# A change to a kernel

A Trainium2 kernel in Tile. Each change is traced through the code before it is run; then its result is given, and at the end why.

## The inputs

From the reference program:

~~~python
D_MODEL = 1024
BATCH = 1
SEQ = 2048
DEPTH = 1
DEC_BATCH = 8
DEC_SEQ = 4
PAST_LEN = 16384
PAGE_SIZE = 128
HEAD_DIM = 64
MIX_WIDTH = D_MODEL
GROUP_WIDTH = MIX_WIDTH // 4
H_A = GROUP_WIDTH // HEAD_DIM
DK_A = HEAD_DIM
DV_A = HEAD_DIM
H_B = GROUP_WIDTH // HEAD_DIM
P_B = HEAD_DIM
N_B = 64
G_B = 2
H_C = GROUP_WIDTH // HEAD_DIM
DK_C = HEAD_DIM
DV_C = HEAD_DIM
H_D = GROUP_WIDTH // HEAD_DIM
DK_D = HEAD_DIM
DV_D = HEAD_DIM
CONV_K = 4
CHUNK = 64
D_FF = 4 * D_MODEL
EPS = 1e-6
NEG = -1e30
DEEPNORM_ALPHA = (2 * DEPTH) ** 0.25
DEEPNORM_BETA = (8 * DEPTH) ** -0.25
QK_A = H_A * DK_A
W_A = H_A * DV_A
CONV_A_CH = 2 * QK_A + W_A
W_B = H_B * P_B
CONV_B_CH = W_B + 2 * G_B * N_B
QK_C = H_C * DK_C
W_C = H_C * DV_C
QK_D = H_D * DK_D
W_D = H_D * DV_D
MIX_OUT = W_A + W_B + W_C + W_D
IN_SIZES = (CONV_A_CH, W_A, H_A, H_A,
            W_B, CONV_B_CH, H_B,
            QK_C, QK_C, W_C, W_C,
            QK_D, QK_D, W_D, W_D, H_D, H_D)
IN_DIM = sum(IN_SIZES)
~~~

The reference program's inputs, by name, type and shape:

~~~text
x_prompt: float32 [1, 2048, 1024]
x_sample: float32 [8, 4, 1024]
state_a_conv: float32 [1, 8, 3, 768]
state_a_ssm: float32 [1, 8, 4, 64, 64]
state_b_conv: float32 [1, 8, 3, 512]
state_b_ssm: float32 [1, 8, 4, 64, 64]
state_c_ssm: float32 [1, 8, 4, 64, 64]
state_d_cmem: float32 [1, 8, 4, 64, 64]
state_d_nvec: float32 [1, 8, 4, 64]
state_d_mstab: float32 [1, 8, 4]
emb_ln_g: float32 [1024]
emb_ln_b: float32 [1024]
lb_logits_c: float32 [1, 256]
w_in: float32 [1, 1024, 3860]
conv_a_w: float32 [1, 4, 768]
conv_a_b: float32 [1, 768]
a_log_a: float32 [1, 4]
dt_bias_a: float32 [1, 4]
norm_a_g: float32 [1, 256]
conv_b_w: float32 [1, 4, 512]
conv_b_b: float32 [1, 512]
a_log_b: float32 [1, 4]
dt_bias_b: float32 [1, 4]
d_skip_b: float32 [1, 4]
norm_b_g: float32 [1, 256]
norm_c_g: float32 [1, 256]
i_bias_d: float32 [1, 4]
f_bias_d: float32 [1, 4]
norm_d_g: float32 [1, 256]
w_out: float32 [1, 1024, 1024]
ln1_g: float32 [1, 1024]
ln1_b: float32 [1, 1024]
w_up: float32 [1, 1024, 4096]
w_down: float32 [1, 4096, 1024]
ln2_g: float32 [1, 1024]
ln2_b: float32 [1, 1024]
~~~

## The kernel

This version passes the check below. Parts that the changes do not touch are left out, as marked.

~~~python
from collections import deque
from contextlib import ExitStack
import numpy as np
import concourse.bass as bass
import concourse.tile as tile
from concourse import mybir
from concourse._compat import with_exitstack
F32 = mybir.dt.float32
F32R = mybir.dt.float32r
I32 = mybir.dt.int32
U32 = mybir.dt.uint32
AF = mybir.ActivationFunctionType
ALU = mybir.AluOpType
AX = mybir.AxisListType
PSUM = bass.MemoryType.PSUM
DRAM = bass.MemoryType.DRAM
D = 1024
NB = 4
TB = 512
ND = 32
NTM = TB + ND
CPB = TB // 128
FFB = 8
EPS = 1e-6
ALPHA = 2.0 ** 0.25
NEG = -1e30
BIG = 1e30
FDEC = 1
NG = 45
EARLY_P = 6
EARLY_W = 1
RATES = {"ma": 0.7, "mb": 0.85}
PUNITS = ([("rows", "", 0, 0)] + [("copy", "C", i, i) for i in range(2)] + [("copy", "C", i, 6 + i) for i in range(2)]
          + [("copy", "D", i, i) for i in range(6)] + [("cf", "C", i, 0) for i in range(2)]
          + [("conv", "A", i, i) for i in range(6)] + [("gate", "A", i, 6 + i) for i in range(2)]
          + [("conv", "B", i, i) for i in range(4)] + [("gate", "B", i, 4 + i) for i in range(2)]
          + [("gate", "C", i, 8 + i) for i in range(2)] + [("gate", "D", i, 6 + i) for i in range(2)])
NPU = len(PUNITS)
PCOL = {}
def _pcols():
    n = 0
    for name, k in (("cAw", 24), ("cAb", 6), ("cBw", 16), ("cBb", 4), ("nA", 2), ("nB", 2), ("nC", 2), ("nD", 2),
                    ("dsk", 2), ("lbl", 2), ("eg", 8), ("eb", 8), ("l1g", 8), ("l1b", 8),
                    ("gbias", 1), ("alog", 1), ("ibias", 1)):
        PCOL[name] = n
        n += k
    return n
NPAR = _pcols()
CCOL = {}
def _ccols():
    n = 0
    for name, k in (("ident", 128), ("cmask", 128), ("nlm1", 128), ("lmt", 6 * 64), ("lmc", 6 * 64),
                    ("bones", 128), ("ones", 128), ("hsel", 2), ("sgn", 1), ("dmask", 32), ("rmask", 32),
                    ("mb", 128), ("mj", 8)):
        CCOL[name] = n
        n += k
    return n
NCON = _ccols()
def _consts():
    c = np.zeros((128, NCON), np.float32)
    i = np.arange(128)
    def put(name, a, rows=128):
        c[:rows, CCOL[name]:CCOL[name] + a.shape[1]] = a
    put("ident", np.eye(128))
    put("cmask", np.where(i[:, None] <= i[None, :], 0.0, NEG))
    put("nlm1", -((i[:, None] // 2 == i[None, :] // 2) & (i[:, None] % 2 == 0) & (i[None, :] % 2 == 1)).astype(np.float32))
    lmt, lmc = [], []
    for s in (2, 4, 8, 16, 32, 64):
        first = i[(i // s) % 2 == 0]
        lmt.append((i[:, None] // (2 * s) == first[None, :] // (2 * s)) & ((i[:, None] // s) % 2 == 1))
    for s in (1, 2, 4, 8, 16, 32):
        sec = i[(i // s) % 2 == 1]
        lmc.append((i[:, None] // (2 * s) == sec[None, :] // (2 * s)) & ((i[:, None] // s) % 2 == 0))
    put("lmt", np.concatenate(lmt, 1))
    put("lmc", np.concatenate(lmc, 1))
    put("bones", (i[:, None] // 64 == i[None, :] // 64))
    put("ones", np.ones((128, 128)))
    put("hsel", np.stack([i < 64, i >= 64], 1))
    put("sgn", np.where(i < 8, 1.0, -1.0)[:, None])
    j = np.arange(32)
    put("dmask", np.where((j[:, None] // 4 == j[None, :] // 4) & (j[:, None] <= j[None, :]), 0.0, NEG), 32)
    put("rmask", np.broadcast_to((j % 4 != 0)[None, :], (128, 32)))
    mb = np.zeros((128, 4, 32), np.float32)
    mj = np.zeros((32, 4, 2), np.float32)
    for b2 in range(4):
        for par in range(2):
            mb[64 * par:64 * par + 64, b2] = (j // 4 == 2 * b2 + par)
            mj[:, b2, par] = (j // 4 == 2 * b2 + par)
    put("mb", mb.reshape(128, 128))
    put("mj", mj.reshape(32, 8), 32)
    return c
class _Run:
    def __init__(self):
        self.evac = []
        self.streams = {}
        self.credit = {}
    def add(self, name, gen):
        self.streams.setdefault(name, deque()).append(gen)
    def start(self, g):
        if self._adv(g):
            self.evac.append(g)
    @staticmethod
    def _adv(g):
        try:
            next(g)
            return True
        except StopIteration:
            return False
    def tick(self, fast=False):
        self.evac = [g for g in list(self.evac) if self._adv(g)]
        for name, q in self.streams.items():
            c = self.credit.get(name, 0.0) + (1.0 if fast else RATES.get(name, 1.0))
            if c >= 1.0:
                c -= 1.0
                if q and not self._adv(q[0]):
                    q.popleft()
            self.credit[name] = c
    def later(self, n, fn):
        def g():
            for _ in range(n):
                yield
            fn()
        self.start(g())
    def until(self, cond):
        n = 0
        while not cond():
            self.tick(True)
            n += 1
            assert n < 20000
def _stagger(gens, gap):
    live, todo, n = [], deque(gens), 0
    while live or todo:
        if todo and n % gap == 0:
            live.append(todo.popleft())
        nxt = []
        for g in live:
            if _Run._adv(g):
                nxt.append(g)
        live = nxt
        n += 1
        yield
@with_exitstack
def kernel_body(ctx: ExitStack, tc: tile.TileContext, t):
    nc = tc.nc
    R = _Run()
    cst = ctx.enter_context(tc.tile_pool(name="cst", bufs=1))
    sb1 = ctx.enter_context(tc.tile_pool(name="sb1", bufs=1))
    sb2 = ctx.enter_context(tc.tile_pool(name="sb2", bufs=2))
    sb3 = ctx.enter_context(tc.tile_pool(name="sb3", bufs=3))
    gp = ctx.enter_context(tc.tile_pool(name="gp", bufs=NG))
    sb4 = ctx.enter_context(tc.tile_pool(name="sb4", bufs=4))
    a2p = ctx.enter_context(tc.tile_pool(name="a2p", bufs=6))
    a1p = ctx.enter_context(tc.tile_pool(name="a1p", bufs=7))
    b2p = ctx.enter_context(tc.tile_pool(name="b2p", bufs=3))
    b1p = ctx.enter_context(tc.tile_pool(name="b1p", bufs=12))
    psd = ctx.enter_context(tc.tile_pool(name="psd", bufs=4, space=PSUM))
    psa = ctx.enter_context(tc.tile_pool(name="psa", bufs=2, space=PSUM))
    psb = ctx.enter_context(tc.tile_pool(name="psb", bufs=2, space=PSUM))
    drp = ctx.enter_context(tc.tile_pool(name="drp", bufs=1, space=DRAM))
    V, S, G, T = nc.vector, nc.scalar, nc.gpsimd, nc.tensor
    mult, add, sub = ALU.mult, ALU.add, ALU.subtract
    vmax, vmin = ALU.max, ALU.min
    def dma(out, in_):
        nc.sync.dma_start(out=out, in_=in_)
    def A(out, in_, func, scale=1.0, bias=0.0):
        S.activation(out=out, in_=in_, func=func, scale=scale, bias=bias)
    def ln(out, in_, scale=1.0, bias=0.0):
        A(out, in_, AF.Ln, scale, bias)
    def ex(out, in_, scale=1.0, bias=0.0):
        A(out, in_, AF.Exp, scale, bias)
    def cp(out, in_, scale=1.0):
        A(out, in_, AF.Copy if scale == 1.0 else AF.Identity, scale)
    def tt(out, a, b, op, eng=None):
        (eng or V).tensor_tensor(out=out, in0=a, in1=b, op=op)
    def ts(out, a, s1, op0, s2=None, op1=None, eng=None):
        if op1 is None:
            (eng or V).tensor_scalar(out=out, in0=a, scalar1=s1, scalar2=None, op0=op0)
        else:
            (eng or V).tensor_scalar(out=out, in0=a, scalar1=s1, scalar2=s2, op0=op0, op1=op1)
    def stt(out, a, s, b, op0, op1):
        V.scalar_tensor_tensor(out=out, in0=a, scalar=s, in1=b, op0=op0, op1=op1)
    def bcf(ap, n):
        a = ap.unsqueeze(len(ap.shape))
        return a.to_broadcast(list(ap.shape) + [n])
    def bc1(ap, n):
        a = ap.unsqueeze(1)
        return a.to_broadcast([ap.shape[0], n] + list(ap.shape[1:]))
    def mm(out, lhsT, rhs, start=True, stop=True):
        T.matmul(out, lhsT=lhsT, rhs=rhs, start=start, stop=stop)
    def g2(dt=F32):
        return gp.tile([128, NTM], dt, tag="g", name="g")
    def _sub(pool, tag, width):
        def f(*shape):
            n = 1
            for x in shape:
                n *= x
            x = pool.tile([128, width], F32, tag=tag, name=tag)[:, 0:n]
            if len(shape) == 2:
                x = x.rearrange("p (a b) -> p a b", a=shape[0])
            elif len(shape) == 3:
                x = x.rearrange("p (a b c) -> p a b c", a=shape[0], b=shape[1])
            return x
        return f
    ta2 = _sub(a2p, "a2", 512)
    ta1 = _sub(a1p, "a1", 256)
    tb2 = _sub(b2p, "b2", 512)
    tb1 = _sub(b1p, "b1", 260)
    ctx.enter_context(tc.manual_schedule())
    S.preload_act_table_set("natural_log_exp_and_others")
    con = cst.tile([128, NCON], F32, name="con")
    par = cst.tile([128, NPAR], F32, name="par")
    dma(con, t["consts"])
    dma(par, t["params"])
    lng = cst.tile([128, D], F32, name="lng")
    lnb = cst.tile([128, D], F32, name="lnb")
    def C(name, n, off=0, rows=128):
        return con[0:rows, CCOL[name] + off:CCOL[name] + off + n]
    def PR(name, i=0, rows=128):
        return par[0:rows, PCOL[name] + i:PCOL[name] + i + 1]
    ident = C("ident", 128)
    ones = C("ones", 128)
    bones = C("bones", 128)
    def tr(out, in_, k=128):
        T.transpose(out=out, in_=in_, identity=con[0:k, CCOL["ident"]:CCOL["ident"] + k])
    kzA = cst.tile([128, 4, 128], F32, name="kzA")
    kzD = cst.tile([128, 4, 128], F32, name="kzD")
    SA = cst.tile([128, 2, 2, 64], F32, name="SA")
    SB = cst.tile([128, 2, 2, 64], F32, name="SB")
    SC = cst.tile([128, 2, 2, 64], F32, name="SC")
    SD = cst.tile([128, 2, 2, 65], F32, name="SD")
    for z in (kzA, kzD, SA, SB, SC, SD):
        G.memset(z, 0.0)
    haloA = [cst.tile([128, 3], F32, name=f"haloA{i}") for i in range(6)]
    haloB = [cst.tile([128, 3], F32, name=f"haloB{i}") for i in range(4)]
    for z in haloA + haloB:
        G.memset(z, 0.0)
    epsT = cst.tile([128, 1], F32, name="epsT")
    G.memset(epsT, EPS)
    gb = cst.tile([16, 1], F32, name="gb")
    tt(gb, PR("gbias", 0, 16), C("sgn", 1, 0, 16), mult)
    negA = cst.tile([16, 1], F32, name="negA")
    ex(negA, PR("alog", 0, 16))
    ts(negA, negA, -1.0, mult)
    m0 = cst.tile([16, 8], F32, name="m0")
    dma(m0, t["m_init"])
    mprev = cst.tile([16, 1], F32, name="mprev")
    G.memset(mprev, 0.0)
    lbt = cst.tile([128, 2], F32, name="lbt")
    lb1 = cst.tile([128, 2], F32, name="lb1")
    lmx = cst.tile([128, 2], F32, name="lmx")
    lse = cst.tile([128, 2], F32, name="lse")
# ... lines 252 to 255 left out
    lsum = cst.tile([128, 2], F32, name="lsum")
    ts(lsum, lse, 0.0, add)
    V.reciprocal(out=lsum, in_=lsum)
    tt(lse, lse, lsum, mult)
    tt(lbt, lse, lse, sub)
    ts(lb1, lbt, -1.0, mult, 1.0, add)
    hTd = [drp.tile([128, 8, TB], F32, name=f"hTd{b}") for b in range(NB)]
    yTd = [drp.tile([128, 8, TB], F32, name=f"yTd{b}") for b in range(NB)]
    hTx = drp.tile([128, 8, ND], F32, name="hTx")
    yTx = drp.tile([128, 8, ND], F32, name="yTx")
    UD_ = {}
    for b in range(NB):
        UD_[b] = {g: drp.tile([CPB, 128, k, 128], F32, name=f"U{g}{b}") for g, k in (("A", 8), ("B", 6), ("C", 10), ("D", 8))}
    UX = {g: drp.tile([128, k, ND], F32, name=f"X{g}") for g, k in (("A", 8), ("B", 6), ("C", 10), ("D", 8))}
    RB = [drp.tile([2, 16, TB], F32, name=f"RB{b}") for b in range(NB)]
    RBx = drp.tile([2, 16, ND], F32, name="RBx")
    units = []
    wst = {"nload": 0, "nsplit": 0, "cur": 0}
    raws, his = {}, {}
    def w_pump():
        cur = wst["cur"]
        while wst["nload"] < min(cur + 5, len(units)):
            i = wst["nload"]
            w = sb4.tile([128, 4, 128], F32, tag="wraw", name="wraw")
            dma(w, units[i])
            raws[i] = w
            wst["nload"] += 1
            if wst["nsplit"] < min(cur + 3, wst["nload"]):
                w_split()
        while wst["nsplit"] < min(cur + 3, len(units)):
            w_split()
    def w_split():
        i = wst["nsplit"]
        w = raws.pop(i)
        hi = sb4.tile([128, 4, 128], F32R, tag="whi", name="whi")
        lo = sb4.tile([128, 4, 128], F32R, tag="wlo", name="wlo")
        cp(hi, w)
        tt(lo, w, hi.bitcast(F32), sub, G)
        his[i] = (hi, lo)
        wst["nsplit"] += 1
    def pieces(nt):
        if nt <= 512:
            return [(psd.tile([128, 512], F32, tag="d", name="pd"), 0, nt)]
        h = nt // 2
        return [(psd.tile([128, 512], F32, tag="d", name="pd"), 0, h), (psd.tile([128, 512], F32, tag="d", name="pd"), h, nt - h)]
    def gemm(ps, xs):
        nk = len(xs)
        first = True
        for k0 in range(0, nk, 4):
            w_pump()
            hi, lo = his.pop(wst["cur"])
            wst["cur"] += 1
            for kk in range(4):
                xh, xl = xs[k0 + kk]
                last = k0 + kk == nk - 1
                seq = ((hi, xh), (lo, xh), (hi, xl))
                for n, (w, x) in enumerate(seq):
                    for p, c0, cn in ps:
                        mm(p[:, 0:cn], w[:, kk, :], x[:, c0:c0 + cn], start=first, stop=last and n == 2)
                    first = False
                if kk % 2 == 1:
                    R.tick()
    def segs(ps, nt):
        out = []
        for p, c0, cn in ps:
            out.append((p[:, 0:cn], c0, c0 + cn))
        return out
    def rstd_small(dst, var, n, w, scale=1.0):
        l = sb2.tile([128, w], F32, tag="rsl", name="rsl")
        ln(l[:n], var, scale, epsT[:n])
        ex(dst, l[:n], -0.5)
    def ln_rs(mv, n, w):
        rs = sb4.tile([128, w], F32, tag=f"brs{w}", name="brs")
        v = sb4.tile([128, w], F32, tag=f"bv{w}", name="bv")
        y2 = sb4.tile([128, w], F32, tag=f"by2{w}", name="by2")
        nm = sb4.tile([128, w], F32, tag=f"bnm{w}", name="bnm")
# ... lines 332 to 342 left out
    XS = {}
    pend = {}
    accs = {}
    def split_kt(st, k, nt):
        hi = g2(F32R)
        lo = g2(F32R)
        if k % 2:
            cp(hi[:, 0:nt], st[:, 0:nt])
        else:
            V.tensor_copy(hi[:, 0:nt], st[:, 0:nt])
        tt(lo[:, 0:nt], st[:, 0:nt], hi[:, 0:nt].bitcast(F32), sub)
        return hi, lo
    def split_next(key):
        if not pend[key]:
            return
        k, st, nt = pend[key].popleft()
        XS[key].append(split_kt(st, k, nt))
    def queue_set(key, tiles, nt):
        pend[key] = deque((k, x, nt) for k, x in enumerate(tiles))
        XS[key] = []
    def fin_set(key):
        R.until(lambda: key in pend)
        while pend[key]:
            split_next(key)
        return XS.pop(key)
    def affine_t(out, p, k, g, b_, i):
        if i % 2:
            A(out, p, AF.Identity, PR(g, k), PR(b_, k))
        else:
            ts(out, p, PR(g, k), mult, PR(b_, k), add)
    def ln0_start():
        tiles = [(t["x_prompt"][i * 128:i * 128 + 128, :], 128) for i in range(CPB)] + [(t["x_sample"], ND)]
        xs = []
        for src, n in tiles:
            x = [g2(), g2()]
            for half in range(2):
                dma(x[half][:n, 0:512], src[:, half * 512:half * 512 + 512])
            xs.append(x)
        w_pump()
        for (src, n), x in zip(tiles, xs):
            st = sb2.tile([128, 2, 6], F32, tag="bst", name="bst")
            for half in range(2):
                V.bn_stats(out=st[:n, half, :], in_=x[half][:n, 0:512])
            mv = sb2.tile([128, 1, 2], F32, tag="bmv", name="bmv")
# ... lines 387 to 390 left out
        px = psa.tile([128, 512], F32, tag="a", name="pa_")
        hT[0] = []
        for k in range(8):
            half, j = k // 4, k % 4
            p = psd.tile([128, 512], F32, tag="d", name="pd")
# ... lines 396 to 400 left out
            affine_t(h[:, TB:NTM], px[:, k * ND:k * ND + ND], k, "eg", "eb", k + 1)
            hT[0].append(h)
            hi, lo = g2(F32R), g2(F32R)
            if k % 2:
# ... lines 405 to 407 left out
            tt(lo, h, hi.bitcast(F32), sub)
            XS.setdefault(("P", 0), []).append((hi, lo))
            dma(hTd[0][:, k, :], h[:, 0:TB])
            dma(hTx[:, k, :], h[:, TB:NTM])
    def ln0(b):
        hT[b] = [g2() for _ in range(8)]
        def one(i):
# ... lines 415 to 420 left out
            st = sb2.tile([128, 2, 6], F32, tag="bst", name="bst")
            for half in range(2):
                V.bn_stats(out=st[:, half, :], in_=x[half][:, 0:512])
            mv = sb2.tile([128, 1, 2], F32, tag="bmv", name="bmv")
# ... lines 425 to 432 left out
            for half in range(2):
                p = psd.tile([128, 512], F32, tag="d", name="pd")
# ... lines 435 to 440 left out
        yield from _stagger([one(i) for i in range(CPB)], 5)
# ... lines 442 to 447 left out
    def y_pre(b):
        nt = NTM if b == FDEC else TB
        need = [(b, "a"), (b, "b")] + ([("x", "a"), ("x", "b")] if b == FDEC else [])
        while not all(x in done["mix"] for x in need):
            yield
        st = []
        for k in range(8):
            st.append(load_kt(yTd[b], yTx, k, nt))
            yield
        queue_set(("W", b), st, nt)
# ... lines 458 to 460 left out
    def load_kt(src, srcx, k, nt):
        st = g2()
        dma(st[:, 0:TB], src[:, k, :])
        if nt > TB:
            dma(st[:, TB:nt], srcx[:, k, :])
        return st
    TSB = {}
    def sgm(z, nt):
        a = g2()
        V.tensor_scalar(out=a[:, 0:nt].bitcast(I32), in0=z[:, 0:nt].bitcast(I32), scalar1=0x7fffffff, scalar2=None, op0=ALU.bitwise_and)
        yield None
        ex(a[:, 0:nt], a[:, 0:nt], -1.0)
        ln(a[:, 0:nt], a[:, 0:nt], 1.0, 1.0)
        yield None
        stt(a[:, 0:nt], z[:, 0:nt], 0.0, a[:, 0:nt], vmin, sub)
        yield None
        ex(a[:, 0:nt], a[:, 0:nt])
        yield a
    def store_u(b, g, slot, z, nt):
        dma(UD_[b][g][:, :, slot, :].rearrange("c p t -> p c t"), z[:, 0:TB].rearrange("p (c t) -> p c t", c=CPB))
        if nt > TB:
            dma(UX[g][:, slot, :], z[:, TB:nt])
    def evac_copy(ps, nt, scale=1.0):
        z = g2()
        for p, a, e in segs(ps, nt):
            cp(z[:, a:e], p, scale)
        return z
    def u_copy(b, ps, nt, g, slot, scale=1.0):
        z = evac_copy(ps, nt, scale)
        for _ in range(4):
            yield
        store_u(b, g, slot, z, nt)
    def u_gate(b, ps, nt, g, slot, norm, silu):
        z = evac_copy(ps, nt)
        for a in sgm(z, nt):
            yield
        if silu:
            if norm is None:
                tt(z[:, 0:nt], z[:, 0:nt], a[:, 0:nt], mult)
            else:
                stt(z[:, 0:nt], z[:, 0:nt], norm, a[:, 0:nt], mult, mult)
        else:
            ts(z[:, 0:nt], a[:, 0:nt], norm, mult)
        for _ in range(4):
            yield
        store_u(b, g, slot, z, nt)
    def u_conv(b, ps, nt, g, j):
        w0 = "cAw" if g == "A" else "cBw"
        bn = "cAb" if g == "A" else "cBb"
        halo = (haloA if g == "A" else haloB)[j]
        cst_o, cst_s, cs_i = ("pa_conv", "sa_conv", "a_conv_in") if g == "A" else ("pb_conv", "sb_conv", "b_conv_in")
        r = g2()
        G.tensor_copy(r[:, 0:3], halo)
        if nt > TB:
            rx = sb2.tile([128, 8, 7], F32, tag="prx", name="prx")
            dma(rx[:, :, 0:3], t[cs_i][j * 128:j * 128 + 128])
        for p, a, e in segs(ps, nt):
            if a < TB:
                e1 = min(e, TB)
                cp(r[:, 3 + a:3 + e1], p[:, 0:e1 - a])
            if e > TB:
                a1 = max(a, TB)
                cp(rx[:, :, 3:7], p[:, a1 - a:e - a].rearrange("p (b t) -> p b t", b=8))
        z = g2()
        yield
        G.tensor_copy(halo, r[:, TB:TB + 3])
        if b == NB - 1:
            dma(t[cst_o][j * 128:j * 128 + 128], r[:, TB:TB + 3])
        if nt > TB:
            dma(t[cst_s][j * 128:j * 128 + 128], rx[:, :, 4:7])
        w = [PR(w0, j * 4 + k) for k in range(4)]
        A(z[:, 0:TB], r[:, 0:TB], AF.Identity, w[0], PR(bn, j))
        if nt > TB:
            zx = z[:, TB:nt].rearrange("p (b t) -> p b t", b=8)
            A(zx, rx[:, :, 0:4], AF.Identity, w[0], PR(bn, j))
        yield
        for k in range(1, 4):
            stt(z[:, 0:TB], r[:, k:k + TB], w[k], z[:, 0:TB], mult, add)
            if nt > TB:
                stt(zx, rx[:, :, k:k + 4], w[k], zx, mult, add)
        for a in sgm(z, nt):
            yield
        tt(z[:, 0:nt], z[:, 0:nt], a[:, 0:nt], mult)
        if g == "A" and j < 4:
            yield
            A(a[:, 0:nt], z[:, 0:nt], AF.Square)
            yield
            pp = pieces(nt)
            for p, c0, cn in pp:
                mm(p[:, 0:cn], bones, a[:, c0:c0 + cn])
            for p, c0, cn in pp:
                ln(a[:, c0:c0 + cn], p[:, 0:cn], 1.0, epsT)
            ex(a[:, 0:nt], a[:, 0:nt], -0.5)
            yield
            stt(z[:, 0:nt], z[:, 0:nt], 0.125 if j < 2 else 1.0, a[:, 0:nt], mult, mult)
        for _ in range(4):
            yield
        store_u(b, g, j, z, nt)
    def u_cf(b, ps, nt, i):
        z = evac_copy(ps, nt)
        for a in sgm(z, nt):
            yield
        ts(a[:, 0:nt], a[:, 0:nt], lb1[:, i:i + 1], mult, lbt[:, i:i + 1], add)
        k = g2()
        ts(k[:, 0:nt], a[:, 0:nt], -1.0, mult, 1.0, add)
        ts(a[:, 0:nt], a[:, 0:nt], 1e-19, vmax)
        yield
        ln(a[:, 0:nt], a[:, 0:nt])
        yield
        for c in range(CPB):
            sl = slice(c * 128, c * 128 + 128)
            V.tensor_tensor_scan(out=z[:, sl], data0=ones, data1=a[:, sl], initial=0.0, op0=mult, op1=add)
        if nt > TB:
            V.tensor_tensor_scan(out=z[:, TB:nt], data0=C("rmask", 32), data1=a[:, TB:nt], initial=0.0, op0=mult, op1=add)
        for _ in range(3):
            yield
        store_u(b, "C", 4 + i, k, nt)
        yield
        store_u(b, "C", 2 + i, z, nt)
    RW = cst.tile([128, NTM], F32, name="RW")
    G.memset(RW, 0.0)
    def u_rows(b, ps, nt):
        rw = RW
        z = g2()[0:16]
        it = g2()[0:16]
        for p, a, e in segs(ps, nt):
            A(z[:, a:e], p[0:16], AF.Identity, C("sgn", 1, 0, 16), gb)
            A(it[:, a:e], p[32:48], AF.Identity, 1.0, par[32:48, PCOL["ibias"]:PCOL["ibias"] + 1])
        yield
        e_ = g2()[0:16]
# ... lines 591 to 597 left out
        ts(d_[w], e_[w], 2.0, add)
        V.reciprocal(out=d_[w], in_=d_[w])
        yield
        tt(e_[w], e_[w], d_[w], mult)
# ... lines 602 to 618 left out
        V.tensor_tensor_scan(out=m_[:, 0:TB], data0=lg[:, 0:TB], data1=it[:, 0:TB], initial=mprev, op0=add, op1=vmax)
# ... lines 620 to 657 left out
        pp = psd.tile([128, 512], F32, tag="d", name="pd")
# ... lines 659 to 661 left out
        if nt > TB:
            px = psd.tile([128, 512], F32, tag="d", name="pd")
            tr(px[0:ND, 0:128], rw[:, TB:nt])
        todo = [("p", pp, 128, CPB)] + ([("x", px, ND, 1)] if nt > TB else [])
        for nm, q, n, cc in todo:
            qv = q[:n, 0:cc * 128].rearrange("p (c k) -> p c k", c=cc)
            tsb = cst.tile([128, cc, 16], F32, name=f"tsb{b}{nm}")
            be = cst.tile([128, cc, 4], F32, name=f"be{b}{nm}")
            eg = cst.tile([128, cc, 4], F32, name=f"eg{b}{nm}")
            we = cst.tile([128, cc, 12], F32, name=f"we{b}{nm}")
            em = cst.tile([128, cc, 4], F32, name=f"em{b}{nm}")
# ... lines 673 to 679 left out
    def u_gen(b, u, ps, nt):
        kind, g, i, slot = PUNITS[u]
        if kind == "rows":
            return u_rows(b, ps, nt)
        if kind == "cf":
            return u_cf(b, ps, nt, i)
        if kind == "conv":
            return u_conv(b, ps, nt, g, i)
        if kind == "copy":
            return u_copy(b, ps, nt, g, slot, 0.125 if (g, slot) in (("D", 2), ("D", 3)) else 1.0)
        return u_gate(b, ps, nt, g, slot, None if g == "B" else PR("n" + g, i), g in "AB")
    class MC:
        pass
    def chunk(b, c, dec):
        m = MC()
        m.dec = dec
        m.n = ND if dec else 128
        m.i = c
        if dec:
            m.U = UX
            m.rb = RBx[0]
            m.rs = RBx[1]
            q = TSB[(b, "x")]
            c = 0
            m.mask = C("dmask", 32, 0, 32)
            m.yT = yTx
        else:
            m.U = {g: UD_[b][g][c] for g in "ABCD"}
            m.rb = RB[b][0][:, c * 128:c * 128 + 128]
            m.rs = RB[b][1][:, c * 128:c * 128 + 128]
            q = TSB[(b, "p")]
            m.mask = C("cmask", 128)
            m.yT = yTd[b][:, :, c * 128:c * 128 + 128]
        n = m.n
        m.tsb, m.be, m.eg, m.we, m.em = (x[:n, c, :] for x in q)
        return m
    def loadE(m, k0):
        E = m.t2(4, 128)
        n = m.n
        dma(E[:n, :, 0:n], m.rb[k0:k0 + 4, :].partition_broadcast(n))
        return E
    def maskE(m, E):
        n = m.n
        tt(E[:n, :, 0:n], E[:n, :, 0:n], bc1(m.mask, 4), add, G)
    def expE(m, E, k0):
        n = m.n
        for k in range(4):
            ex(E[:n, k, 0:n], E[:n, k, 0:n], 1.0, m.tsb[:, 4 + k0 + k:5 + k0 + k])
    def load_rs(m, k0):
        if m.dec:
            e = m.t1(4, ND)
            dma(e, m.rs[k0:k0 + 4, :].partition_broadcast(128))
        else:
            e = m.t1(2, 128)
            for h in range(2):
                dma(e[64 * h:64 * h + 64], m.rs[k0 + h:k0 + 4:2, :].partition_broadcast(64))
        return e
    def dup(m, src):
        d = m.t1(4, ND)
        for p_ in range(2):
            for i in range(2):
                for h in range(2):
                    dma(d[64 * p_:64 * p_ + 64, 2 * i + h, :], src[64 * h:64 * h + 64, i, :])
        return d
    def xpand(m, q):
        x = m.t2(4, 4, ND)
        mb = C("mb", 128).rearrange("p (b t) -> p b t", b=4)
        for b2 in range(4):
            tt(x[:, b2], q, bc1(mb[:, b2, :], 4), mult, G)
        return x
    def decay_x(e):
        dc = sb1.tile([128, 4, 4], F32, tag="xdc", name="xdc")
        for p_ in range(2):
            sl = slice(64 * p_, 64 * p_ + 64)
            ev = e[sl].rearrange("p k (b a t) -> p b k a t", a=2, t=4)
            V.tensor_copy(dc[sl], ev[:, :, :, p_, 3])
        return dc
    def load_st(src, w):
        out = []
        for i in range(2):
            x = g2()[:, 0:8 * w].rearrange("p (b k v) -> p b k v", b=2, k=4)
            dma(x, src[:, 2 * i:2 * i + 2])
            out += [x[:, 0], x[:, 1]]
        return out
    def state_x(m, psp, st_in, st_out, kTM, kper, rhs, dc, w):
        n = m.n
        mj = C("mj", 8, 0, ND).rearrange("p (b a) -> p b a", b=4)
        for b2 in range(4):
# ... lines 768 to 774 left out
            yield
            tt(st_in[b2], st_in[b2], bcf(dc[:, b2, :], w), mult)
            tt(st_in[b2], st_in[b2], pv, add)
            dma(st_out[:, b2], st_in[b2])
            yield
    def rms_y(m, o4, psp, gate, y):
# ... lines 781 to 783 left out
        ss = sb2.tile([128, 4], F32, tag="ss", name="ss")
        yield
        V.tensor_reduce(out=ss[:n], in_=sq[:n], axis=AX.X, op=add)
        rs = sb2.tile([128, 4], F32, tag="rs", name="rs")
# ... lines 788 to 796 left out
    def pa():
        return psa.tile([128, 512], F32, tag="a", name="pa_")
    def pb():
        return psb.tile([128, 512], F32, tag="b", name="pb_")
    def st_update(Sx, dec, p, w):
        d = bcf(dec, 2 * w)
        sv = Sx.rearrange("p i h v -> p i (h v)")
        tt(sv, sv, d, mult)
        pv = p[:, 0:4 * w].rearrange("p (i h v) -> p i h v", i=2, h=2)
        for h in range(2):
            sl = slice(64 * h, 64 * h + 64)
            tt(Sx[sl, :, h, :], Sx[sl, :, h, :], pv[sl, :, h, :], add)
    def f4(x):
        return x.rearrange("p h v -> p (h v)")
    def gen_A(m):
# ... lines 812 to 815 left out
        la = sb1.tile([128, 6, 128], F32, tag="laA", name="laA")
# ... lines 817 to 820 left out
        E = loadE(m, 0)
# ... lines 822 to 848 left out
        U = ta2(4, 128)
        for h in range(4):
            stt(U[:n, h, 0:n], pk[:n, h * n:h * n + n], m.be[:, h:h + 1], E[:n, h, 0:n], mult, mult)
        X = ta2(4, 128)
# ... lines 853 to 855 left out
        at = E
# ... lines 857 to 866 left out
        for li, s in enumerate(lv):
# ... lines 868 to 873 left out
            Q = ta1(4, 64)
# ... lines 875 to 888 left out
            X = ta2(4, 128)
# ... lines 890 to 920 left out
        if dec:
            for k in range(4):
                for b2 in range(4):
                    mm(po[:n, k * 64:k * 64 + 64], qx[:, b2, k, :], st[b2][:, k, :], b2 == 0, False)
                mm(po[:n, k * 64:k * 64 + 64], at[:n, k, 0:n], u[:n, k, :], False, True)
            yield from state_x(m, pa, st, t["sa_ssm"], kT, lambda k: kT[:n, k, :], ud, decay_x(er), 64)
            yield "pre"
        else:
            for i in range(2):
                mm(po[:, i * 128:i * 128 + 128], qe[:, i, :], SA[:, i].rearrange("p h v -> p (h v)"), True, False)
                for h in (2 * i, 2 * i + 1):
                    mm(po[:, h * 64:h * 64 + 64], at[:, h, :], u[:, h, :], False, h % 2 == 1)
            pS = pa()
            for i in range(2):
# ... lines 935 to 939 left out
    def gen_B(m):
# ... lines 941 to 943 left out
        la = sb1.tile([128, 8, 128], F32, tag="laC", name="laC")[:, 0:4]
# ... lines 945 to 948 left out
        E = loadE(m, 4)
# ... lines 950 to 975 left out
        at = E
# ... lines 977 to 985 left out
        if dec:
# ... lines 987 to 990 left out
            for k in range(4):
                for b2 in range(4):
                    mm(po[:n, k * 64:k * 64 + 64], qx[:, b2, k, :], st[b2][:, k, :], b2 == 0, False)
                mm(po[:n, k * 64:k * 64 + 64], at[:n, k, 0:n], xd4[:n, k, :], False, True)
            bv = bT[:n].rearrange("p (g c) -> p g c", g=2)
            yield from state_x(m, pb, st, t["sb_ssm"], None, lambda k: bv[:, k % 2, :], xw4, decay_x(er), 64)
        else:
# ... lines 998 to 1000 left out
            for i in range(2):
                mm(po[:, i * 128:i * 128 + 128], ce[:, i, :], SB[:, i].rearrange("p h v -> p (h v)"), True, False)
                for k in (2 * i, 2 * i + 1):
                    mm(po[:, k * 64:k * 64 + 64], at[:, k, :], xd4[:, k, :], False, k % 2 == 1)
            pS = pb()
            mm(pS[:, 0:256], bT, xw.rearrange("p i g v -> p (i g v)"))
# ... lines 1007 to 1036 left out
    def gen_C(m):
# ... lines 1038 to 1040 left out
        la = sb1.tile([128, 8, 128], F32, tag="laC", name="laC")
# ... lines 1042 to 1062 left out
        dg = sb2.tile([128, 4], F32, tag="dgC", name="dgC")
        V.tensor_copy(dg[:n], pd[:n, 0:4])
        at = tb2(4, 128)
# ... lines 1066 to 1104 left out
        yield from _stagger([level(li, s) for li, s in enumerate(lv)], 1)
# ... lines 1106 to 1118 left out
        else:
# ... lines 1120 to 1123 left out
            dc = sb2.tile([128, 2], F32, tag="dcC", name="dcC")
            yield
            V.tensor_copy(dc, qe[:, :, 127])
            tt(qe, qe, q_, mult)
        tt(kb[:, :, 0:n], kb[:, :, 0:n], k_, mult)
# ... lines 1129 to 1132 left out
        if dec:
            for k in range(4):
                for b2 in range(4):
                    mm(po[:n, k * 64:k * 64 + 64], qx[:, b2, k, :], st[b2][:, k, :], b2 == 0, False)
                mm(po[:n, k * 64:k * 64 + 64], at[:n, k, 0:n], vT[:n, k, :], False, True)
        else:
            for i in range(2):
                mm(po[:, i * 128:i * 128 + 128], qe[:, i, :], SC[:, i].rearrange("p h v -> p (h v)"), True, False)
                for h in (2 * i, 2 * i + 1):
                    mm(po[:, h * 64:h * 64 + 64], at[:, h, :], vT[:, h, :], False, h % 2 == 1)
        yield "pre"
        kT = tb1(4, 64)
# ... lines 1145 to 1148 left out
        else:
# ... lines 1150 to 1152 left out
            yield
            st_update(SC, dc, pS, 64)
        yield from rms_y(m, po[:n, 0:256].rearrange("p (h v) -> p h v", h=4), pb, zt, y)
        m.store(4, y)
    def gen_D(m):
# ... lines 1158 to 1161 left out
        la = sb1.tile([128, 8, 128], F32, tag="laC", name="laC")[:, 0:6]
# ... lines 1163 to 1166 left out
        E = loadE(m, 8)
# ... lines 1168 to 1190 left out
        at = E
# ... lines 1192 to 1197 left out
        if dec:
# ... lines 1199 to 1201 left out
            for k in range(4):
                for b2 in range(4):
                    mm(ov[:, k, :], qx[:, b2, k, :], st[b2][:, k, :], b2 == 0, False)
                mm(ov[:, k, :], at[:n, k, 0:n], va[:n, k, :], False, True)
            yield from state_x(m, pb, st, t["sd_mem"], None, lambda k: kT[:n, k, :], vw, decay_x(er), 65)
            yield "pre"
        else:
# ... lines 1209 to 1211 left out
            for i in range(2):
                mm(po[:, i * 130:i * 130 + 130], qe[:, i, :], SD[:, i].rearrange("p h v -> p (h v)"), True, False)
                for h in (2 * i, 2 * i + 1):
                    mm(ov[:, h, :], at[:, h, :], va[:, h, :], False, h % 2 == 1)
            pS = pb()
            for i in range(2):
# ... lines 1218 to 1220 left out
        dn = sb2.tile([128, 4], F32, tag="dnD", name="dnD")
        A(dn[:n], ov[:, :, 64], AF.Abs)
        yield
        tt(dn[:n], dn[:n], m.em, vmax)
        V.reciprocal(out=dn[:n], in_=dn[:n])
        hh = tb1(4, 64)
        tt(hh[:n], ov[:, :, 0:64], bcf(dn[:n], 64), mult)
# ... lines 1228 to 1231 left out
    def mix_stream(which):
        fns = (gen_A,) if which == "a" else (gen_B, gen_C, gen_D)
        jobs = []
        for b in range(NB):
            for c, dec in [(c, False) for c in range(CPB)] + ([(0, True)] if b == 0 else []):
                for f in fns:
                    mark = None
                    if f is fns[-1]:
                        if dec:
                            mark = ("x", which)
                        elif c == CPB - 1:
                            mark = (b, which)
                    jobs.append((b, c, dec, f, mark))
        def begin(i):
            b, c, dec, f, mark = jobs[i]
            m = chunk(b, c, dec)
            def store(k, y):
                def go():
                    dma(m.yT[:, k:k + 2, :], y[:, :, 0:m.n])
                    if mark:
                        done["mix"].add(mark)
                R.later(4, go)
            m.store = store
            g = f(m)
            next(g)
            return g
        nxt = None
        for i in range(len(jobs)):
            g = nxt
            nxt = None
            if g is None:
                while jobs[i][0] not in done["P"]:
                    yield
                g = begin(i)
                for _ in range(4):
                    yield
            for mark in g:
                if mark == "pre" and i + 1 < len(jobs) and jobs[i + 1][0] in done["P"]:
                    nxt = begin(i + 1)
                yield
        if which == "a":
            dma(t["pa_ssm"], SA)
        else:
            dma(t["pb_ssm"], SB)
            dma(t["pc_ssm"], SC)
            dma(t["pd_mem"], SD)
    def u_wrap(b, g):
        yield from g
        npd[b] += 1
        if npd[b] == NPU:
            done["P"].add(b)
    npd = {b: 0 for b in range(NB)}
    def do_P(b, xs, nt):
        for u in range(NPU):
            ps = pieces(nt)
            gemm(ps, xs)
            R.start(u_wrap(b, u_gen(b, u, ps, nt)))
    def w_evac(ps, nt, acc, st):
        for p, a, e in segs(ps, nt):
            stt(acc[:, a:e], st[:, a:e], ALPHA, p, mult, add)
        yield
    def do_W(b, xs, nt):
        acc = accs[b] = []
        st = deque(load_kt(hTd[b], hTx, d, nt) for d in range(2))
        for d in range(8):
            if d + 2 < 8:
                st.append(load_kt(hTd[b], hTx, d + 2, nt))
            ps = pieces(nt)
            gemm(ps, xs)
            acc.append(g2())
            R.start(w_evac(ps, nt, acc[d], st.popleft()))
    def tok_tiles(nt):
        out = [(i * 128, 128) for i in range(CPB)]
        if nt > TB:
            out.append((TB, ND))
        return out
    def to_tm(acc, c0, n, x, mv):
        st = sb2.tile([128, 2, 6], F32, tag="bst", name="bst")
        for half in range(2):
            p = psd.tile([128, 512], F32, tag="d", name="pd")
            for j in range(4):
                tr(p[:n, j * 128:j * 128 + 128], acc[half * 4 + j][:, c0:c0 + n])
            cp(x[half][:n, 0:512], p[:n])
            V.bn_stats(out=st[:n, half, :], in_=p[:n])
            yield
        V.bn_aggr(out=mv[:n, 0, :], in_=st[:n])
    def ln1(b, nt):
        acc = accs[b]
        def one(c0, n):
            x = [g2(), g2()]
            mv = sb2.tile([128, 1, 2], F32, tag="bmv", name="bmv")
# ... lines 1323 to 1328 left out
            for half in range(2):
                p = psd.tile([128, 512], F32, tag="d", name="pd")
# ... lines 1331 to 1338 left out
    def ln2(b, nt):
        acc = accs[b]
        def one(c0, n):
            x = [g2(), g2()]
            mv = sb2.tile([128, 1, 2], F32, tag="bmv", name="bmv")
# ... lines 1344 to 1358 left out
    def r_evac(ps, nt, out):
        r = g2()
        for p, a, e in segs(ps, nt):
            A(r[:, a:e], p, AF.Relu)
        yield
        tt(r[:, 0:nt], r[:, 0:nt], r[:, 0:nt], mult, G)
        hi = g2(F32R)
        cp(hi[:, 0:nt], r[:, 0:nt])
        lo = g2(F32R)
        tt(lo[:, 0:nt], r[:, 0:nt], hi[:, 0:nt].bitcast(F32), sub)
        out.append((hi, lo))
    def d_evac(ps, nt, acc, first):
        for p, a, e in segs(ps, nt):
            if first:
                stt(acc[:, a:e], acc[:, a:e], ALPHA, p, mult, add)
            else:
                tt(acc[:, a:e], acc[:, a:e], p, add)
        yield
    def f_nt(b):
        return NTM if b == FDEC else TB
    def do_F(b):
# ... lines 1380 to 1387 left out
        def up(c):
            ps = pieces(nt)
            gemm(ps, xs)
            R.start(r_evac(ps, nt, r2[c]))
        for c in range(FFB):
# ... lines 1393 to 1399 left out
            R.until(lambda: len(r2[c]) == 4)
            if b and c == 0:
                R.until(lambda: b - 1 in done["ln2"])
            for d in range(8):
# ... lines 1404 to 1407 left out
    def fill_units():
        P = lambda: [units.extend([t["w_in_u"][u, 0], t["w_in_u"][u, 1]]) for u in range(NPU)]
        W = lambda: [units.extend([t["w_out_u"][d, 0], t["w_out_u"][d, 1]]) for d in range(8)]
# ... lines 1411 to 1413 left out
        for b in range(NB):
            f = 0
            for c in range(FFB):
                for j in range((4 if c == 0 else 3) + (1 if c + 1 < FFB else 0)):
                    units.extend([t["w_up_u"][f, 0], t["w_up_u"][f, 1]])
                    f += 1
                if c == FFB - 1 and b + 1 < NB:
                    W()
                units.extend(t["w_dn_u"][c, d] for d in range(8))
# ... lines 1423 to 1425 left out
    dma(lnb, t["ln2_b"].partition_broadcast(128))
    R.add("ma", mix_stream("a"))
    R.add("mb", mix_stream("b"))
    for b in range(NB):
        if b:
# ... lines 1431 to 1442 left out
    R.add("ln", ln2(NB - 1, f_nt(NB - 1)))
    R.until(lambda: not R.evac and not any(R.streams.values()))
_OUT = {
    "y_prompt": (2048, D), "y_sample": (ND, D),
# ... lines 1447 to 1451 left out
_KP = [0, 2, 1, 3]
def _layout(i):
    f = lambda x: np.ascontiguousarray(x, dtype=x.dtype)
    g = {k: np.asarray(v) for k, v in i.items()}
    a = {}
    a["x_prompt"] = g["x_prompt"].reshape(2048, D)
    a["x_sample"] = g["x_sample"].reshape(ND, D)
    w = g["w_in"][0]
    z = np.zeros((D, 1), w.dtype)
    off = np.cumsum([0, 768, 256, 4, 4, 256, 512, 4, 256, 256, 256, 256, 256, 256, 256, 256, 4, 4])
    col = {n: w[:, off[k]:off[k + 1]] for k, n in enumerate(
# ... lines 1463 to 1465 left out
    def unit(x):
        nk = x.shape[0] // 512
        return f(x.reshape(nk, 4, 128, -1, 128).transpose(3, 0, 2, 1, 4))
    a["w_in_u"] = unit(wi)
# ... lines 1470 to 1473 left out
    def put(name, v):
        p[:v.shape[0], PCOL[name]:PCOL[name] + v.shape[1]] = v
    def tl(v):
        return v.reshape(-1, 128).T
# ... lines 1478 to 1498 left out
    def st(x):
        return f(x.reshape(4, 2, 4, 64, -1).transpose(1, 3, 0, 2, 4).reshape(128, 4, 4, -1))
# ... lines 1501 to 1503 left out
    a["d_mem_in"] = st(np.concatenate([g["state_d_cmem"][0], g["state_d_nvec"][0][..., None]], -1))
    return {k: f(v) for k, v in a.items()}
def _unlayout(o):
    def ps(x):
        y = np.stack([x[64 * h:64 * h + 64, :, h] for h in range(2)])
        return np.ascontiguousarray(y.transpose(2, 0, 1, 3).reshape(1, 1, 4, 64, -1))
    def ss(x):
        return np.ascontiguousarray(x.reshape(2, 64, 4, 4, -1).transpose(2, 0, 3, 1, 4).reshape(1, 8, 4, 64, -1))
# ... lines 1512 to 1521 left out
def kernel(**inputs):
    import concourse.bacc as _bacc
    from concourse.bass_utils import run_bass_kernel_spmd as _run
    nc = _bacc.Bacc("TRN2", target_bir_lowering=False, num_devices=1)
    lay = _layout(inputs)
    arrays, t = {}, {}
    for name, a in lay.items():
        arrays[f"in_{name}_dram"] = a
        t[name] = nc.dram_tensor(f"in_{name}_dram", a.shape, mybir.dt.from_np(a.dtype), kind="ExternalInput").ap()
    for name, shape in _OUT.items():
        t[name] = nc.dram_tensor(f"out_{name}_dram", shape, F32, kind="ExternalOutput").ap()
    with tile.TileContext(nc) as tc:
        kernel_body(tc, t)
    r = _run(nc, [arrays], core_ids=[0])
    return _unlayout({name: r.results[0][f"out_{name}_dram"] for name in _OUT})
~~~

## The check

Each version is built for the chip and then run in the instruction-level simulator with its race detector on. The run must end, and the outputs must be finite and agree with the reference within bounds. A version can fail by a data race, a semaphore race, a deadlock, NaN or inf, wrong values, a read of memory that it has not written, or a refusal by the build. The simulator fills memory that was never written with NaN and refuses most reads of bytes that still belong to an earlier tile. Tile gives a tile its slot at its first write; tiles of one tag take their slots in the order in which the code first writes them, while other ready work may be reordered; a deadlock over slots is found when the kernel is built.

## Change 1, to the kernel above

~~~diff
--- before.py
+++ after.py
@@ -29,7 +29,8 @@
 NG = 45
 EARLY_P = 6
 EARLY_W = 1
-RATES = {"ma": 0.7, "mb": 0.85}
+SLACK = 0.0
+SLACK_E = 0.3
 PUNITS = ([("rows", "", 0, 0)] + [("copy", "C", i, i) for i in range(2)] + [("copy", "C", i, 6 + i) for i in range(2)]
           + [("copy", "D", i, i) for i in range(6)] + [("cf", "C", i, 0) for i in range(2)]
           + [("conv", "A", i, i) for i in range(6)] + [("gate", "A", i, 6 + i) for i in range(2)]
@@ -89,44 +90,100 @@
     put("mb", mb.reshape(128, 128))
     put("mj", mj.reshape(32, 8), 32)
     return c
+class _Task:
+    def __init__(self, gen):
+        self.gen = gen
+        self.ready = 0.0
+        self.base = 0.0
+        self.last = None
+        self.end = 0.0
 class _Run:
     def __init__(self):
         self.evac = []
         self.streams = {}
-        self.credit = {}
+        self.clock = {"pe": 0.0, "act": 0.0, "dve": 0.0, "pool": 0.0, "dma": 0.0}
+        self.main = _Task(None)
+        self.cur = self.main
+        self.moved = False
     def add(self, name, gen):
-        self.streams.setdefault(name, deque()).append(gen)
-    def start(self, g):
+        self.streams.setdefault(name, deque()).append(_Task(gen))
+    def start(self, gen):
+        g = _Task(gen)
         if self._adv(g):
             self.evac.append(g)
-    @staticmethod
-    def _adv(g):
+    def _adv(self, g):
+        old = self.cur
+        self.cur = g
+        g.base = g.ready
+        g.last = None
         try:
-            next(g)
+            next(g.gen)
+            if g.last is None:
+                g.ready = max(g.ready, self.clock["pe"] + 0.2)
             return True
         except StopIteration:
             return False
+        finally:
+            self.cur = old
+            self.moved = self.moved or g.last is not None
+    def cost(self, eng, dur, lat):
+        g, c = self.cur, self.clock
+        t0 = c[eng]
+        if g is not self.main:
+            t0 = max(t0, g.base)
+            if g.last is not None and g.last != eng:
+                t0 = max(t0, g.end)
+        c[eng] = t0 + dur
+        if g is not self.main:
+            g.last = eng
+            g.end = max(t0 + dur + lat, g.end)
+            g.ready = max(g.ready, g.end)
+    def hold(self, us):
+        g = self.cur
+        g.ready = max(g.ready, self.clock["pe"]) + us
     def tick(self, fast=False):
-        self.evac = [g for g in list(self.evac) if self._adv(g)]
-        for name, q in self.streams.items():
-            c = self.credit.get(name, 0.0) + (1.0 if fast else RATES.get(name, 1.0))
-            if c >= 1.0:
-                c -= 1.0
-                if q and not self._adv(q[0]):
-                    q.popleft()
-            self.credit[name] = c
-    def later(self, n, fn):
-        def g():
-            for _ in range(n):
-                yield
-            fn()
-        self.start(g())
+        self.moved = False
+        def ok(g, slack):
+            return fast or g.ready <= self.clock["pe"] + slack
+        self.evac = [g for g in list(self.evac) if not ok(g, SLACK_E) or self._adv(g)]
+        for q in self.streams.values():
+            if q and ok(q[0], SLACK) and not self._adv(q[0]):
+                q.popleft()
     def until(self, cond):
         n = 0
         while not cond():
-            self.tick(True)
+            self.tick()
+            if not self.moved:
+                t = [g.ready for g in self.evac] + [q[0].ready for q in self.streams.values() if q]
+                self.clock["pe"] = max([self.clock["pe"] + 0.05] + ([min(t)] if t else []))
             n += 1
             assert n < 20000
+class _Eng:
+    def __init__(self, run, name, eng, cost):
+        self.__dict__.update(_run=run, _name=name, _eng=eng, _cost=cost)
+    def __getattr__(self, fn):
+        f = getattr(self._eng, fn)
+        def call(*a, **k):
+            r = f(*a, **k)
+            out = k["out"] if "out" in k else a[0]
+            n = 1
+            for x in out.shape[1:]:
+                n *= x
+            self._run.cost(self._name, self._cost(fn, n, out, k), 0.15)
+            return r
+        return call
+def _pe_cost(fn, n, out, k):
+    if fn == "transpose":
+        return 0.107
+    if k["lhsT"].dtype == F32R:
+        return n * 0.000417
+    return max(n, out.shape[0]) * 0.00084
+def _dve_cost(fn, n, out, k):
+    return 0.06 + n * (0.00625 if fn == "reciprocal" else 0.0021 if fn == "tensor_tensor_scan" else 0.00106)
+def _act_cost(fn, n, out, k):
+    return 0.09 + n * 0.0008
+def _pool_cost(fn, n, out, k):
+    return 0.08 + n * {"tensor_tensor": 0.0024, "tensor_scalar": 0.0013, "tensor_copy": 0.0036}.get(fn, 0.001)
 def _stagger(gens, gap):
     live, todo, n = [], deque(gens), 0
     while live or todo:
@@ -134,8 +191,11 @@
             live.append(todo.popleft())
         nxt = []
         for g in live:
-            if _Run._adv(g):
+            try:
+                next(g)
                 nxt.append(g)
+            except StopIteration:
+                pass
         live = nxt
         n += 1
         yield
@@ -157,11 +217,15 @@
     psa = ctx.enter_context(tc.tile_pool(name="psa", bufs=2, space=PSUM))
     psb = ctx.enter_context(tc.tile_pool(name="psb", bufs=2, space=PSUM))
     drp = ctx.enter_context(tc.tile_pool(name="drp", bufs=1, space=DRAM))
-    V, S, G, T = nc.vector, nc.scalar, nc.gpsimd, nc.tensor
+    V = _Eng(R, "dve", nc.vector, _dve_cost)
+    S = _Eng(R, "act", nc.scalar, _act_cost)
+    G = _Eng(R, "pool", nc.gpsimd, _pool_cost)
+    T = _Eng(R, "pe", nc.tensor, _pe_cost)
     mult, add, sub = ALU.mult, ALU.add, ALU.subtract
     vmax, vmin = ALU.max, ALU.min
     def dma(out, in_):
         nc.sync.dma_start(out=out, in_=in_)
+        R.cost("dma", 0.55, 2.5)
     def A(out, in_, func, scale=1.0, bias=0.0):
         S.activation(out=out, in_=in_, func=func, scale=scale, bias=bias)
     def ln(out, in_, scale=1.0, bias=0.0):
@@ -206,7 +270,7 @@
     tb2 = _sub(b2p, "b2", 512)
     tb1 = _sub(b1p, "b1", 260)
     ctx.enter_context(tc.manual_schedule())
-    S.preload_act_table_set("natural_log_exp_and_others")
+    nc.scalar.preload_act_table_set("natural_log_exp_and_others")
     con = cst.tile([128, NCON], F32, name="con")
     par = cst.tile([128, NPAR], F32, name="par")
     dma(con, t["consts"])
@@ -313,8 +377,7 @@
                     for p, c0, cn in ps:
                         mm(p[:, 0:cn], w[:, kk, :], x[:, c0:c0 + cn], start=first, stop=last and n == 2)
                     first = False
-                if kk % 2 == 1:
-                    R.tick()
+                R.tick()
     def segs(ps, nt):
         out = []
         for p, c0, cn in ps:
@@ -487,8 +550,8 @@
         return z
     def u_copy(b, ps, nt, g, slot, scale=1.0):
         z = evac_copy(ps, nt, scale)
-        for _ in range(4):
-            yield
+        R.hold(1.0)
+        yield
         store_u(b, g, slot, z, nt)
     def u_gate(b, ps, nt, g, slot, norm, silu):
         z = evac_copy(ps, nt)
@@ -501,8 +564,8 @@
                 stt(z[:, 0:nt], z[:, 0:nt], norm, a[:, 0:nt], mult, mult)
         else:
             ts(z[:, 0:nt], a[:, 0:nt], norm, mult)
-        for _ in range(4):
-            yield
+        R.hold(1.0)
+        yield
         store_u(b, g, slot, z, nt)
     def u_conv(b, ps, nt, g, j):
         w0 = "cAw" if g == "A" else "cBw"
@@ -553,8 +616,8 @@
             ex(a[:, 0:nt], a[:, 0:nt], -0.5)
             yield
             stt(z[:, 0:nt], z[:, 0:nt], 0.125 if j < 2 else 1.0, a[:, 0:nt], mult, mult)
-        for _ in range(4):
-            yield
+        R.hold(1.0)
+        yield
         store_u(b, g, j, z, nt)
     def u_cf(b, ps, nt, i):
         z = evac_copy(ps, nt)
@@ -572,8 +635,8 @@
             V.tensor_tensor_scan(out=z[:, sl], data0=ones, data1=a[:, sl], initial=0.0, op0=mult, op1=add)
         if nt > TB:
             V.tensor_tensor_scan(out=z[:, TB:nt], data0=C("rmask", 32), data1=a[:, TB:nt], initial=0.0, op0=mult, op1=add)
-        for _ in range(3):
-            yield
+        R.hold(1.0)
+        yield
         store_u(b, "C", 4 + i, k, nt)
         yield
         store_u(b, "C", 2 + i, z, nt)
@@ -748,7 +811,7 @@
             tt(x[:, b2], q, bc1(mb[:, b2, :], 4), mult, G)
         return x
     def decay_x(e):
-        dc = sb1.tile([128, 4, 4], F32, tag="xdc", name="xdc")
+        dc = sb2.tile([128, 4, 4], F32, tag="xdc", name="xdc")
         for p_ in range(2):
             sl = slice(64 * p_, 64 * p_ + 64)
             ev = e[sl].rearrange("p k (b a t) -> p b k a t", a=2, t=4)
@@ -1246,14 +1309,18 @@
             b, c, dec, f, mark = jobs[i]
             m = chunk(b, c, dec)
             def store(k, y):
-                def go():
+                def go(ready):
+                    R.cur.ready = ready
+                    R.hold(1.0)
+                    yield
                     dma(m.yT[:, k:k + 2, :], y[:, :, 0:m.n])
                     if mark:
                         done["mix"].add(mark)
-                R.later(4, go)
+                R.start(go(R.cur.ready))
             m.store = store
-            g = f(m)
-            next(g)
+            g = _Task(f(m))
+            g.ready = R.cur.ready
+            R._adv(g)
             return g
         nxt = None
         for i in range(len(jobs)):
@@ -1263,9 +1330,9 @@
                 while jobs[i][0] not in done["P"]:
                     yield
                 g = begin(i)
-                for _ in range(4):
-                    yield
-            for mark in g:
+            R.cur.ready = max(R.cur.ready, g.ready)
+            yield
+            for mark in g.gen:
                 if mark == "pre" and i + 1 < len(jobs) and jobs[i + 1][0] in done["P"]:
                     nxt = begin(i + 1)
                 yield
~~~

### Trace

1. Hunks in order.
- `RATES` is replaced by `SLACK = 0.0` and `SLACK_E = 0.3`.
- `_Run` is rewritten around `_Task` and a clock per engine; `later` is removed; `_Eng` and four cost functions are added.
- `_stagger` calls `next(g)` directly.
- `V, S, G, T` become `_Eng` wrappers; `dma` adds `R.cost("dma", 0.55, 2.5)`.
- The table preload uses `nc.scalar`.
- `gemm` ticks after every `kk` instead of every second one. PSUM tag "d" (4 slots) and tag "g" (45 slots) are touched through the interleaving.
- `u_copy`, `u_gate`, `u_conv`, `u_cf`: fixed yields become `R.hold(1.0)` plus one yield; lifetimes of "g" tiles change.
- `xdc` moves from `sb1` (1 slot) to `sb2` (2 slots).
- `store` uses `R.start(go(...))`; `begin` returns a `_Task`; the job loop iterates `g.gen`.

2. Do the wrappers alter any instruction? `call` runs `f(*a, **k)` unchanged, then takes `k["out"]` or `a[0]`. `mm` passes `out` positionally and `lhsT` by keyword, so `k["lhsT"]` exists. `tr` passes `out=` and `_pe_cost` returns before `lhsT`. `G.memset(z, 0.0)` and `V.tensor_copy(dc, ...)` give `a[0]` with a shape. The preload, whose `a[0]` is a string, was moved to `nc.scalar`. Operands and engines are as before. Calls in the left-out parts of gen_A to gen_D, ln0, ln1, ln2, state_x, rms_y, u_rows and do_F are not printed.

3. `xdc` grows by one slot of 4×4×4 = 64 bytes per partition. `decay_x` writes both partition halves before `state_x` reads `dc`. The SBUF total cannot be formed from the printed lines.

4. Can a task started inside a tick be lost? `self.evac = [g for g in list(self.evac) if ...]` reassigns the list, so an append made during it disappears. The printed nested start is in `store`, called from gen_A to gen_D, which run in the stream loop after the reassignment. The append survives. `R.start(go(R.cur.ready))` evaluates `ready` first; `_adv` restores `self.cur` in `finally`.

5. Is read-after-write through DRAM still traced in order? `done["P"].add(b)` follows `yield from g` for all `NPU` units, so every `store_u` is traced before `begin(i)`. `done["mix"].add(mark)` follows the `dma` in `go`, and only the last function's store carries the mark. Could the mark precede an earlier store? In stream "b", the `ready` passed to each `go` is the stream task's, which only rises through `max`. Evac tasks are visited in list order against one rising clock. The earlier store therefore goes out no later than the marked one. One exception is a store reached under the inner `_Task`, but `begin` advances only to the first yield.

6. Does `until` end? When nothing moved, the PE clock jumps to the smallest `ready`, at least +0.05. A polling task gets `clock["pe"] + 0.2`. 20000 ticks then cover at least 1000 units of idle time. The assert is unlikely to fire.

7. PSUM tag "d" for the projection. `R.start` runs the first evac step at once, and it holds the copies out of `ps` in `evac_copy`, `u_conv`, `w_evac`, `d_evac`, `r_evac`. These readers are traced directly after the gemm, as before. With `nt = 544`, `pieces` takes 2 tiles of 272 columns, held through the gemm. In `u_conv` with `j < 4`, `pp = pieces(nt)` takes 2 more inside a tick; its `mm` and `ln` lie in one step. That makes 2 + 2 = 4 slots. A second conv task in the same tick waits for the `ln` readers already traced. `u_rows` holds `pp` and `px`; its yields are left out. `to_tm` reads `p` before its yield; ln0, ln1, ln2 bodies are left out.

8. Why trace order matters. `tc.manual_schedule()` is active. The Trainium skill, PSUM — Partial Sum Buffer, states that ScalarE, VectorE and GpSimdE queues are strict FIFO and matmuls run in program order. Tiles of one tag are first written in code order. If more than `bufs` tiles of a tag are open at one trace point, the newest first write waits for a release. That release may depend on an instruction queued behind it, or on a later tile of the same tag. This is a slot deadlock found at build.

9. Tag "g" during `do_P`. `xs` holds 8 × 2 = 16 tiles of 45. Evac lifetime before: 4 ticks per unit (8 `kk`, every second one). `u_conv` A has yields 1 + 1 + 4 + 3 + 4 = 13 ticks, about 3.3 units, 3 tiles each: about 10 tiles. After: 8 ticks per unit, gated by the clock. One unit costs 24 × 512 × 0.000417 = 5.1 on "pe". Per conv unit, "dve" takes 3 `stt` + 2 in `sgm` + `tt` + `stt` = 7 × 0.60 = 4.2. "act" takes about 9 × 0.5 = 4.5, plus 2 weight splits `cp(hi, w)` = 1.0, giving 5.5. That exceeds 5.1 before the streams add their work.

10. Does the backlog have a bound? `cost` for `main` never waits on "act" or "dve". When `clock["act"]` runs ahead of `clock["pe"]`, each evac task's `ready` follows "act", and `ok` refuses it while `gemm` keeps starting units. For gate units "act" takes 4 × 0.5 + 1.0 = 3.0, below 5.1, so lag drains there. The 10 conv units and 2 `cf` units are where it grows, and from block 1 on the two mix streams load the same clocks. Those streams throttle themselves with `SLACK = 0.0`, which limits the lag somewhat. Each unfinished conv, gate or `cf` task holds 2 to 3 "g" tiles, and each now also waits on `hold(1.0)` and a DMA step. Beside the 16 of `xs`, `hT[b]` for the next block takes 8, `ln0` tiles staggered take more, and the decode jobs take 2 each in `load_st` plus early W and split tiles. That leaves about 15 to 20 slots, or 5 to 7 conv tasks. No printed line caps the count at 45.

11. Small tags. `prx` has 2 slots; `rx` in block 0 lives from the first step through the `stt(zx, rx...)` step, three steps. A third conv start with the first still before step three needs a lag of two units, about 10; block 0 has no mix work, so it holds. Stream tags (`a1`, `a2`, `b1`, `b2`, `psa`, `psb`) keep their internal order. Shared tag `ss` (2 slots) is allocated before a yield but first written after it; the reader of `ss` lies in left-out lines. The delayed `go` holds `y` longer, by a clock-dependent amount, while the next job allocates.

12. Weighing. Arithmetic, operands and flags are unchanged, and the DRAM hand-offs close at `done["P"]` and `done["mix"]`, so wrong values and races rank low. The whole interleaving is new, pool depths stay fixed except `xdc`, and tile lifetimes are no longer bounded by a tick count. The likeliest first failure is a slot deadlock at build on tag "g" or a tag shared across streams. It is possible rather than proven, since do_F, y_pre, ln0 and the driver loop are left out. A pass remains plausible if the lag stays under about five conv tasks. The forecast is a deadlock.

Verdict before the run: it deadlocks (chance of passing: 42 in 100).

### Result

The version passed the check.

## Why change 1 passed

A near version deadlocked:

~~~text
DeadlockException: Deadlock detected!
Tile xdc_8341 (needed by I-8342, InstTensorCopy from kernel.py::167) is waiting for a slot of tag 'xdc' (without tag= or offset=, a tile's tag is its name) of pool 'sb1' (bufs=1); all of that tag's slots are held by xdc_8017.
If the tiles on a line above must be live at the same time, raise bufs= for their tag or give some of them another tag.
  line 1600, in kernel: with tile.TileContext(nc) as tc:
~~~

From that version to this one:

~~~diff
--- before.py
+++ after.py
@@ -812,5 +812,5 @@
         return x
     def decay_x(e):
-        dc = sb1.tile([128, 4, 4], F32, tag="xdc", name="xdc")
+        dc = sb2.tile([128, 4, 4], F32, tag="xdc", name="xdc")
         for p_ in range(2):
             sl = slice(64 * p_, 64 * p_ + 64)
~~~

The interleaving is new, and the exposed place is tag "xdc". `decay_x` is called from both mix streams: gen_A in stream "a", gen_B, gen_C and gen_D in stream "b". Its tile `dc` stays live across the yields of `state_x`, being read in each of the four trips by `tt(st_in[b2], st_in[b2], bcf(dc[:, b2, :], w), mult)`. That read and the first write `V.tensor_copy(dc[sl], ...)` both run on VectorE, whose queue is strict FIFO by the Trainium skill, PSUM — Partial Sum Buffer.

The message supplies the rule: tiles of one tag that are live together need that many slots. In the near version xdc_8341, needed by the copy I-8342, waits for the single `sb1` slot held by xdc_8017. The holder likely belongs to the other stream's decode job, with readers traced behind that copy. The message does not name the generators. The build found this, so no program resulted.

The line `dc = sb2.tile([128, 4, 4], F32, tag="xdc", name="xdc")` gives two slots, one per stream. In the printed gen_A and gen_D, `yield "pre"` follows `state_x`, so the next job starts after the last read of `dc`. The original kernel passed with one slot, likely because the fixed `RATES` pacing kept the two decode jobs apart.

On a chip. No chip run of this version is shown, and a pass in the simulator leaves that open.

The trace in hindsight. Step 9 miscounted: "act" takes about 9 × 0.5 = 4.5 ... giving 5.5. That exceeds 5.1". At `nt` = 512 the printed `u_conv` has 8 ScalarE instructions for `g == "A"` and `j < 4`: `cp`, Identity, three in `sgm`, Square, `ln`, `ex`. That gives 4.0 + 1.0 = 5.0. "pe" takes 5.12 plus 0.43 for the `bones` matmul. The other six conv units cost 2.5 + 1.0 = 3.5. A `cf` unit costs 5 × 0.5 + 1.0 = 3.5 on "act" and about 4.3 on "dve", both below 5.12. Step 10 was therefore wrong to name the 10 conv units and 2 `cf` units as the place where the lag grows. These units alone build no backlog, so step 10's overflow of tag "g" rested only on the load of the mix streams, which it did not count. The passing version has no such deadlock.

Step 3 treated the hunk as space only: "`xdc` grows by one slot". It never listed the callers of `decay_x`. The printed calls in both streams and the yields in `state_x` showed that this hunk closes the hazard that step 8 described. Step 12 named "a tag shared across streams" without checking it against that hunk.

To carry over. When a change reorders how generator streams interleave in the trace, list each tag used by more than one stream and held across a yield, and compare the tiles live together with `bufs`. Recount the instructions per engine before forecasting an overflow from a backlog estimate.
